# A change to a kernel

A Trainium2 kernel in Tile for eight cores. Each change is traced through the code before it is run; then its result is given, and at the end why.

## The inputs

From the reference program:

~~~python
D_MODEL = 1024
BATCH = 1
SEQ = 512
DEPTH = 1
DEC_BATCH = 1
DEC_SEQ = 1024
PAST_LEN = 128
GRID_W = 64
HGRN_HEADS = 4
HGRN_DK = 128
HGRN_DV = 128
HGRN_WIDTH = HGRN_HEADS * HGRN_DV
CHUNK = 64
NA_HEADS = 8
NA_DH = 64
NA_WIDTH = NA_HEADS * NA_DH
NA_KH_MAX = 8
NA_KW = 16
NA_QBLK = 16
NA_KBAND = 32
D_FF = 2816
EPS = 1e-6
IN_COLS = 5 * HGRN_WIDTH + 3 * NA_WIDTH
SPLITS = [HGRN_WIDTH, 2 * HGRN_WIDTH, 3 * HGRN_WIDTH, 4 * HGRN_WIDTH, 5 * HGRN_WIDTH,
          5 * HGRN_WIDTH + NA_WIDTH, 5 * HGRN_WIDTH + 2 * NA_WIDTH]
kernel_name = "hymba_hgrn2_natten_encoder"
_drawn_inputs = setup_float32
def setup_float32(seed: int = 0) -> dict:
    key = jax.random.key(0)
    ks = jax.random.split(key, 14)
    n = jax.random.normal
    return {
        "x_prompt": n(ks[0], (BATCH, SEQ, D_MODEL), jnp.float32),
        "x_sample": n(ks[1], (DEC_BATCH, DEC_SEQ, D_MODEL), jnp.float32),
        "norm_mix_w": 1.0 + 0.1 * n(ks[2], (DEPTH, D_MODEL), jnp.float32),
        "w_in": n(ks[3], (DEPTH, D_MODEL, IN_COLS), jnp.float32) * D_MODEL ** -0.5,
        "hgrn_lb": 0.5 * n(ks[4], (DEPTH + 1, 2, HGRN_WIDTH), jnp.float32),
        "hgrn_gnorm_w": 1.0 + 0.1 * n(ks[5], (DEPTH, HGRN_DV), jnp.float32),
        "na_q_norm_w": 1.0 + 0.1 * n(ks[6], (DEPTH, NA_DH), jnp.float32),
        "na_k_norm_w": 1.0 + 0.1 * n(ks[7], (DEPTH, NA_DH), jnp.float32),
        "na_rpb": 0.1 * n(ks[8], (DEPTH, NA_HEADS, 2 * NA_KH_MAX - 1, 2 * NA_KW - 1), jnp.float32),
        "w_out": n(ks[9], (DEPTH, D_MODEL, D_MODEL), jnp.float32) * D_MODEL ** -0.5,
        "norm_ffn_w": 1.0 + 0.1 * n(ks[10], (DEPTH, D_MODEL), jnp.float32),
        "w_gate": n(ks[11], (DEPTH, D_MODEL, D_FF), jnp.float32) * D_MODEL ** -0.5,
        "w_up": n(ks[12], (DEPTH, D_MODEL, D_FF), jnp.float32) * D_MODEL ** -0.5,
        "w_down": n(ks[13], (DEPTH, D_FF, D_MODEL), jnp.float32) * D_FF ** -0.5,
    }
def setup_float32(seed=0):
    import zlib
    import numpy as np
    out = dict(_drawn_inputs(seed))
    spreads = {}
    factors = {'hgrn_lb': 2.724, 'na_q_norm_w': 4.978, 'na_k_norm_w': 5.375, 'na_rpb': 5.641}
    for name, (base, spread) in spreads.items():
        noise = np.random.default_rng([zlib.crc32(name.encode()), seed]).standard_normal(out[name].shape)
        drawn = base * np.exp(spread * noise) if base else spread * noise
        out[name] = __import__('jax').numpy.asarray(drawn.astype(out[name].dtype))
    for name, factor in factors.items():
        out[name] = (out[name] * factor).astype(out[name].dtype)
    return out
def setup_inputs():
    return {k: jnp.asarray(v).astype(jnp.bfloat16) for k, v in setup_float32(0).items()}
~~~

## The kernel

This version passes the check below.

~~~python
import numpy as np
import ml_dtypes
import concourse.bass as bass
import concourse.tile as tile
from concourse import mybir
from concourse.kernels.custom_comms.mesh import (
    tile_mesh_allgather_device,
    tile_mesh_alltoall_device,
)
BF = mybir.dt.bfloat16
F32 = mybir.dt.float32
U16 = mybir.dt.uint16
ACT = mybir.ActivationFunctionType
ALU = mybir.AluOpType
AX = mybir.AxisListType
PSUM = bass.MemoryType.PSUM
GROUPS = [list(range(8))]
EPS = 1e-6
NEG = -1e30
D = 1024
KT = 8
DFF = 2816
NFF = DFF // 128
SIG_MIN = 4.54e-5
def input_shard_spec():
    eight = ("core_a", "core_b", "hbm")
    return {
        "na_rpb": (None, eight, None, None),
        "x_prompt": (None, eight, None),
        "x_sample": (None, eight, None),
    }
def _consts():
    ident = np.eye(128, dtype=np.float32)
    anti = ident[::-1].copy()
    blk = np.zeros((128, 128), np.float32)
    blk[:64, :64] = 1.0 / 64
    blk[64:, 64:] = 1.0 / 64
    ones_e = np.full((128, 128), 1.0 / 128, np.float32)
    ones_d = np.full((128, 128), 1.0 / 1024, np.float32)
    mats = np.concatenate([ident, anti, blk, ones_e, ones_d], axis=1)
    s = np.arange(128)[:, None]
    t = np.arange(128)[None, :]
    same = (s // 16) == (t // 16)
    mf = (same & (s <= t)).astype(np.uint16)
    mb = (same & (s >= t)).astype(np.uint16)
    masks = np.concatenate([np.tile(mf, (1, 2)), np.tile(mb, (1, 2))], axis=1)
    p = np.arange(128)[::-1]
    r, qc = p // 16, p % 16
    rowm, colm = [], []
    for rows, kr0, r0, nk in ((16, 0, 0, 12), (16, 4, 8, 12)):
        row_start = np.clip(r + r0 - 4, 0, rows - 8)
        kr = kr0 + np.arange(nk)
        rowok = (kr[None] >= row_start[:, None]) & (kr[None] < row_start[:, None] + 8)
        rowm.append(np.where(rowok, 0.0, NEG))
    for j in (0, 1, 3):
        kc = int(np.clip(j * 16 - 8, 0, 32)) + np.arange(32)
        w0 = np.clip(j * 16 + qc - 8, 0, 48)
        colok = (kc[None] >= w0[:, None]) & (kc[None] < w0[:, None] + 16)
        colm.append(np.where(colok, 0.0, NEG))
    namask = np.concatenate(rowm + colm, axis=1)
    bf = ml_dtypes.bfloat16
    return (mats.astype(bf), masks, namask.astype(bf))
def kernel(tc, ins, outs):
    nc = tc.nc
    mats_np, masks_np, namask_np = _consts()
    c_mats = nc.inline_tensor(mats_np, name="c_mats")
    c_masks = nc.inline_tensor(masks_np, name="c_masks")
    c_namask = nc.inline_tensor(namask_np, name="c_namask")
    tpad = nc.dram_tensor("tpad", [25 * 64], BF)
    x_in = [ins["x_prompt"], ins["x_sample"]]
    w_in = ins["w_in"]
    pid = nc.sync.partition_id()
    from contextlib import ExitStack
    with ExitStack() as es:
        cst = es.enter_context(tc.tile_pool(name="cst", bufs=1))
        ps = es.enter_context(tc.tile_pool(name="ps", bufs=1, space=PSUM))
        st3 = es.enter_context(tc.tile_pool(name="st3", bufs=1))
        def mm_tile(nm="mm"):
            return ps.tile([128, 512], F32, name=nm, tag="mm", bufs=3)
        def misc_tile(nm="misc"):
            return ps.tile([128, 512], F32, name=nm, tag="misc", bufs=2)
        def bf_tile(nm="trp"):
            return ps.tile([128, 1024], BF, name=nm, tag="misc", bufs=2)
        def nas_tile(nm="s_"):
            return ps.tile([128, 512], F32, name=nm, tag="nas", bufs=2)
        nat2 = ps.tile([128, 1024], BF, name="nat2")
        turn = [0]
        def nat_tile():
            turn[0] ^= 512
            return nat2[:, turn[0]:turn[0] + 512]
        mats = cst.tile([128, 640], BF, name="mats")
        nc.sync.dma_start(out=mats[:], in_=c_mats[:, :])
        ident, anti = mats[:, 0:128], mats[:, 128:256]
        blk, ones_e, ones_d = mats[:, 256:384], mats[:, 384:512], mats[:, 512:640]
        epst = cst.tile([128, 2], F32, name="epst")
        nc.vector.memset(epst[:, 0:1], EPS)
        nc.vector.memset(epst[:, 1:2], 1.0)
        eps_ap, one_ap = epst[:, 0:1], epst[:, 1:2]
        nc.scalar.preload_act_table_set("natural_log_exp_and_others")
        stage12 = ExitStack()
        hp = stage12.enter_context(tc.tile_pool(name="hp", bufs=1, side="right"))
        wk = stage12.enter_context(tc.tile_pool(name="wk", bufs=1, side="right"))
        late = ExitStack()
        wts = late.enter_context(tc.tile_pool(name="wts", bufs=1))
        wo = wts.tile([128, KT, D], BF, name="wo")
        CH = (6, 6, 6, 4)
        wgu = [wts.tile([128, KT, 2, CH[i] * 128], BF, name=f"wgu{i}") for i in range(2)]
        stage1_ = ExitStack()
        s1 = stage1_.enter_context(tc.tile_pool(name="s1", bufs=1))
        toks = [512, 1024]
        own = []
        for g in range(2):
            n = toks[g] // 8
            t = wk.tile([n, D], BF, name=f"own{g}", tag="D", bufs=2)
            nc.sync.dma_start(out=t[:], in_=x_in[g][0])
            own.append(t)
        wi = s1.tile([128, KT, 576], BF, name="wi")
        w_r = w_in[0].rearrange("(k p) c -> p k c", p=128)
        p64 = nc.sync.snap(pid * 64)
        pv = nc.sync.snap((pid >> 1) * 128)
        def load_w(c0, base, n, off):
            nc.sync.dma_start(out=wi[:, :, c0:c0 + n], in_=w_r[:, :, bass.ds(off + base, n)])
        tp = cst.tile([25, 64], BF, name="tp")
        nc.vector.memset(tp[:], NEG)
        nc.sync.dma_start(out=tp[5:20, 17:48], in_=ins["na_rpb"][0, 0])
        load_w(0, 512, 64, p64)
        load_w(64, 1024, 64, p64)
        load_w(128, 0, 64, p64)
        load_w(192, 2048, 64, p64)
        nc.sync.dma_start(out=tpad[:].rearrange("(a b) -> a b", b=64), in_=tp[:])
        bt = wk.tile([128, 16, 64], BF, name="bt", tag="S32", bufs=1)
        toep = bass.AP(tensor=tpad, offset=65, ap=[[64, 8], [1, 16], [1, 1024]])
        nc.sync.dma_start(out=bt[:].rearrange("p a b -> p (a b)"), in_=toep)
        nab = hp.tile([128, 120], BF, name="nab")
        nc.sync.dma_start(out=nab[:], in_=c_namask[:, :])
        nmw_b = cst.tile([128, 16], BF, name="nmw_b")
        nc.gpsimd.dma_start(out=nmw_b[:, 0:8], in_=ins["norm_mix_w"][0].rearrange("(k p) -> p k", p=128))
        rcv, xoT, hT, mine = [], [], [], []
        for g in range(2):
            n = toks[g] // 8
            rcv.append(st3.tile([128, 8, 2, n], BF, name=f"rcv{g}"))
            xoT.append(st3.tile([128, KT, n], BF, name=f"xoT{g}"))
            hT.append(s1.tile([128, 8, KT, n], BF, name=f"hT{g}"))
            mine.append(wk.tile([128, KT * n], BF, name=f"mine{g}", tag=("kst", "Sb")[g], bufs=1))
        keep = tc.keep_in_program_order
        wm = nas_tile("warm")
        def warm(count):
            for i in range(count):
                keep(nc.tensor.matmul(wm[:], lhsT=ident, rhs=mats[:, 0:512], start=True, stop=True))
        warm(5)
        for g in range(2):
            n = toks[g] // 8
            junk = wk.tile([n, D], BF, name=f"junk{g}", tag="sg", bufs=3)
            ss = hp.tile([n, 2], F32, name=f"ss{g}")
            tc.keep_in_program_order(nc.scalar.activation(junk[:], own[g][:], ACT.Square, accum_out=ss[:, 0:1]))
            nc.scalar.activation(ss[:, 1:2], ss[:, 0:1], ACT.Ln, bias=eps_ap[0:n], scale=1.0 / D)
            nc.scalar.activation(ss[:, 1:2], ss[:, 1:2], ACT.Exp, scale=-0.5)
            nc.vector.tensor_scalar(junk[:], own[g][:], ss[:, 1:2], None, ALU.mult)
            tp_ = bf_tile()
            for k in range(KT):
                keep(nc.tensor.transpose(tp_[:, k * n:(k + 1) * n], junk[:, k * 128:(k + 1) * 128], ident[0:n, 0:n]))
            warm(4 - 4 * g)
            nc.vector.tensor_tensor(mine[g][:].rearrange("p (k n) -> p k n", n=n),
                                    tp_[:, 0:KT * n].rearrange("p (k n) -> p k n", n=n),
                                    nmw_b[:, 0:8].unsqueeze(2).to_broadcast([128, KT, n]), ALU.mult)
            if g == 0:
                tc.keep_in_program_order(
                    nc.vector.tensor_copy(wi[0:1, :, 256:576:64], mine[0][0:1, 0:40].rearrange("p (k a) -> p k a", a=5)))
        load_w(256, 2560, 64, p64)
        load_w(320, 3072, 64, p64)
        load_w(384, 1536, 128, pv)
        load_w(512, 3584, 64, p64)
        hv = [hT[g][:].rearrange("p r k n -> p r (k n)") for g in range(2)]
        with tc.collective(replica_groups=GROUPS, shared_outs=hv, sems=2) as cc:
            for g in range(2):
                cc.remote_dma_broadcast_einops(hv[g], mine[g][:], remote_sem=cc.sems[g], repeat="R p f -> S p R f")
            for g in range(2):
                cc.wait_inc(cc.sems[g], 16, acquire=[hv[g]])
        for g in range(2):
            n = toks[g] // 8
            tp_ = bf_tile()
            for k in range(KT):
                keep(nc.tensor.transpose(tp_[:, k * n:(k + 1) * n], own[g][:, k * 128:(k + 1) * 128], ident[0:n, 0:n]))
            warm(3)
            nc.scalar.copy(xoT[g][:].rearrange("p k n -> p (k n)"), tp_[:, 0:KT * n])
        gp64 = nc.gpsimd.snap(nc.gpsimd.partition_id() * 64)
        vec_b = cst.tile([128, 4], BF, name="vec_b")
        nc.gpsimd.dma_start(out=vec_b[:, 0:1], in_=ins["hgrn_gnorm_w"][0].rearrange("(p o) -> p o", o=1))
        nc.gpsimd.dma_start(out=vec_b[0:64, 1:2], in_=ins["na_q_norm_w"][0].rearrange("(p o) -> p o", o=1))
        nc.gpsimd.dma_start(out=vec_b[64:128, 1:2], in_=ins["na_k_norm_w"][0].rearrange("(p o) -> p o", o=1))
        lb_src = ins["hgrn_lb"]
        for d in range(2):
            nc.gpsimd.dma_start(out=vec_b[d * 64:(d + 1) * 64, 2:4],
                              in_=lb_src[:, d, bass.ds(gp64, 64)].rearrange("l c -> c l"))
        vec = cst.tile([128, 4], F32, name="vec")
        tc.keep_in_program_order(nc.vector.tensor_copy(vec[:], vec_b[:]))
        gw = vec[:, 0:1]
        qkw = vec[:, 1:2]
        nc.vector.tensor_scalar(vec[0:64, 1:2], vec[0:64, 1:2], 0.125, None, ALU.mult)
        lbt = cst.tile([128, 5], F32, name="lbt")
        nc.vector.tensor_sub(lbt[:, 0:1], vec[:, 3:4], vec[:, 2:3])
        nc.scalar.activation(lbt[:, 0:1], lbt[:, 0:1], ACT.Exp)
        nc.vector.tensor_scalar(lbt[:, 1:2], lbt[:, 0:1], 1.0, None, ALU.add)
        nc.vector.reciprocal(lbt[:, 1:2], lbt[:, 1:2])
        nc.vector.tensor_scalar(lbt[:, 2:3], lbt[:, 1:2], -1.0, 1.0, ALU.mult, ALU.add)
        nc.vector.tensor_scalar(lbt[:, 3:4], lbt[:, 2:3], -1.0, None, ALU.mult)
        nc.vector.tensor_copy(lbt[0:64, 4:5], lbt[64:128, 3:4])
        oml, noml = lbt[:, 2:3], lbt[:, 3:4]
        sgn = cst.tile([128, 2], F32, name="sgn")
        for h, v in ((0, -1.0), (1, 1.0)):
            nc.vector.memset(sgn[h * 64:(h + 1) * 64, 0:1], v)
            nc.vector.memset(sgn[h * 64:(h + 1) * 64, 1:2], -v)
        sgk, sgq = sgn[:, 0:1], sgn[:, 1:2]
        scan0 = hp.tile([128, 4, 129], BF, name="scan0")
        nc.gpsimd.memset(scan0[:], 1.0)
        nc.gpsimd.memset(scan0[:, :, 0:1], 0.0)
        masks = hp.tile([128, 2, 256], U16, name="masks")
        land = cst.tile([1, 2], BF, name="land")
        gate = nc.sync.dma_start(out=land[:], in_=hT[1][0:1, 7, 7, 0:2])
        gate_cm = tc.issue_after(gate.ins)
        gate_cm.__enter__()
        wo_r = ins["w_out"][0].rearrange("(k p) c -> p k c", p=128)
        for k in range(0, KT, 2):
            nc.sync.dma_start(out=wo[:, k:k + 2, :], in_=wo_r[:, k:k + 2, :])
        nc.sync.dma_start(out=nmw_b[:, 8:16], in_=ins["norm_ffn_w"][0].rearrange("(k p) -> p k", p=128))
        wg_r = ins["w_gate"][0].rearrange("(k p) c -> p k c", p=128)
        wu_r = ins["w_up"][0].rearrange("(k p) c -> p k c", p=128)
        def load_gu(i, t):
            c0 = sum(CH[:i]) * 128
            n = CH[i] * 128
            for k in range(0, KT, 2):
                nc.sync.dma_start(out=t[:, k:k + 2, 0, :], in_=wg_r[:, k:k + 2, c0:c0 + n])
                nc.sync.dma_start(out=t[:, k:k + 2, 1, :], in_=wu_r[:, k:k + 2, c0:c0 + n])
        nc.sync.dma_start(out=masks[:].rearrange("p a b -> p (a b)"), in_=c_masks[:, :])
        load_gu(0, wgu[0])
        load_gu(1, wgu[1])
        gate_cm.__exit__(None, None, None)
        btj = {}
        for i, j in enumerate((0, 1, 3)):
            cofs = (16, 8, 8, 0)[j]
            btj[j] = hp.tile([128, 16, 32], BF, name=f"bt{j}")
            nc.gpsimd.tensor_tensor(btj[j][:], bt[:, :, cofs:cofs + 32],
                                    nab[:, 24 + i * 32:56 + i * 32].unsqueeze(1).to_broadcast([128, 16, 32]), ALU.add)
        btj[2] = btj[1]
        snd = [hp.tile([128, 8, 2, toks[g] // 8], BF, name=f"snd{g}") for g in range(2)]
        bands = (0, 8, 24, 32)
        KQt = []
        for l in (64, 32, 16):
            Kl = hp.tile([128, 4, 128], BF, name=f"K{l}")
            Ql = hp.tile([128, 4, 128], BF, name=f"Q{l}")
            Kv = Kl[:].rearrange("p c (b t) -> p (c b) t", t=2 * l)
            Qv = Ql[:].rearrange("p c (b t) -> p (c b) t", t=2 * l)
            nc.gpsimd.memset(Kv[0:64, :, l:], 0.0)
            nc.gpsimd.memset(Kv[64:128, :, :l], 0.0)
            nc.gpsimd.memset(Qv[0:64, :, :l], 0.0)
            nc.gpsimd.memset(Qv[64:128, :, l:], 0.0)
            KQt.append((Kl, Ql))
        Qd = hp.tile([128, 4, 2, 128], BF, name="Qd")
        nc.gpsimd.memset(Qd[0:64, :, 1, :], 0.0)
        nc.gpsimd.memset(Qd[64:128, :, 0, :], 0.0)
        bGs = []
        for i in range(2):
            bGs.append(hp.tile([128, 4, 128], BF, name=f"adb{i}"))
            nc.gpsimd.memset(bGs[i][:], 0.0)
        qnbs = []
        for i in range(3):
            qnbs.append(hp.tile([128, 4, 8, 16], BF, name=f"qnb{i}"))
            nc.gpsimd.memset(qnbs[i][64:128], 0.0)
        knt = [hp.tile([128, toks[g]], BF, name=f"kn{g}") for g in range(2)]
        for g in range(2):
            nc.gpsimd.memset(knt[g][64:128, :], 0.0)
        def stage1(g, G):
            T = toks[g]
            st = {}
            hs = hT[g]
            R0, R1 = (0, 8) if g == 0 else (4 * G, 4 * G + 4)
            nvb = hp.tile([64, 2, 4, 4, 32], BF, name=f"nvb{g}{G}", tag="nvb", bufs=2)
            qnb = qnbs[g + G]
            kn = knt[g][:, G * 512:(G + 1) * 512]
            vt = hp.tile([128, 4, 128], BF, name=f"vt{g}{G}")
            def proj(c0, m=128):
                p_ = mm_tile()
                for k in range(KT):
                    nc.tensor.matmul(p_[0:m, :], lhsT=wi[:, k, c0:c0 + m], rhs=hs[:, R0:R1, k, :],
                                     start=(k == 0), stop=(k == KT - 1))
                return p_
            def sigmoid(out, x):
                nc.scalar.activation(out, x, ACT.Exp, scale=-1.0)
                nc.scalar.activation(out, out, ACT.Ln, bias=one_ap)
                nc.scalar.activation(out, out, ACT.Exp, scale=-1.0)
            KK = hp.tile([128, 512], BF, name="KK", tag="KK", bufs=2)
            QQ = hp.tile([128, 512], BF, name="QQ", tag="QQ", bufs=2)
            p_ = proj(0)
            sg = wk.tile([128, 512], F32, name="sg", tag="sg", bufs=3)
            sigmoid(sg[:], p_[:])
            gs = wk.tile([128, 4, 129], F32, name="gs", tag="D", bufs=2)
            nc.gpsimd.memset(gs[0:64, :, 128:129], 0.0)
            nc.gpsimd.memset(gs[64:128, :, 0:1], 0.0)
            sg4 = sg[:].rearrange("p (c t) -> p c t", c=4)
            KK4 = KK[:].rearrange("p (c t) -> p c t", c=4)
            for h in range(2):
                hh = slice(h * 64, (h + 1) * 64)
                nc.vector.tensor_scalar(gs[hh, :, h:h + 128], sg4[hh], SIG_MIN, -1.0, ALU.max, ALU.add)
            for h in range(2):
                hh = slice(h * 64, (h + 1) * 64)
                nc.vector.tensor_scalar(KK4[hh], sg4[hh], SIG_MIN, -1.0, ALU.max, ALU.add)
            gsf = gs[:].rearrange("p c t -> p (c t)")
            nc.scalar.activation(gsf, gsf, ACT.Ln, bias=one_ap, scale=oml)
            B = hp.tile([128, 4, 129], F32, name="B", tag="B", bufs=2)
            nc.vector.tensor_tensor_scan(B[:].rearrange("p c t -> p (c t)"), scan0[:].rearrange("p c t -> p (c t)"),
                                         gs[:].rearrange("p c t -> p (c t)"), 0.0, ALU.mult, ALU.add)
            p_ = proj(128)
            sq = wk.tile([128, 512], F32, name="sq", tag="sg", bufs=3)
            sigmoid(sq[:], p_[:])
            qg = wk.tile([128, 512], BF, name="qg", tag="bfa", bufs=2)
            nc.vector.tensor_tensor(qg[:], sq[:], p_[:], ALU.mult)
            nc.vector.tensor_scalar(QQ[0:64], qg[0:64], lbt[0:64, 3:4], None, ALU.mult)
            nc.vector.tensor_scalar(QQ[64:128], qg[0:64], lbt[0:64, 4:5], None, ALU.mult)
            n = T // 8
            d0, dn = G * 512 // n, 512 // n
            nc.gpsimd.tensor_copy(snd[g][64:128, d0:d0 + dn, 1, :],
                                  qg[64:128, :].rearrange("p (a b) -> p a b", b=n))
            p_ = mm_tile()
            for c in range(4):
                cs = slice(c * 128, (c + 1) * 128)
                if g == 1:
                    for k in range(KT):
                        nc.tensor.matmul(p_[:, cs], lhsT=hs[:, R0 + c, k, :], rhs=wi[:, k, 384:512],
                                         start=(k == 0), stop=(k == KT - 1))
                else:
                    for k in range(KT):
                        for u in range(2):
                            nc.tensor.matmul(p_[u * 64:(u + 1) * 64, cs], lhsT=hs[:, 2 * c + u, k, :],
                                             rhs=wi[:, k, 384:512], start=(k == 0), stop=(k == KT - 1))
            nc.scalar.copy(vt[:].rearrange("p c e -> p (c e)"), p_[:])
            p_ = proj(256)
            sqk = wk.tile([128, 512], BF, name="sqk", tag="bfa", bufs=2)
            nc.scalar.activation(sqk[:], p_[:], ACT.Square)
            m_ = misc_tile()
            nc.tensor.matmul(m_[:], lhsT=blk, rhs=sqk[:], start=True, stop=True)
            rq = wk.tile([128, 512], F32, name="rq", tag="sg", bufs=3)
            nc.scalar.activation(rq[:], m_[:], ACT.Ln, bias=eps_ap)
            nc.scalar.activation(rq[:], rq[:], ACT.Exp, scale=-0.5)
            qn = wk.tile([64, 512], BF, name="qn", tag="bfa", bufs=2)
            nc.vector.scalar_tensor_tensor(qn[:], p_[0:64, :], qkw[0:64], rq[0:64, :],
                                           ALU.mult, ALU.mult)
            nc.vector.scalar_tensor_tensor(kn[0:64, :], p_[64:128, :], qkw[64:128], rq[64:128, :],
                                           ALU.mult, ALU.mult)
            nc.gpsimd.tensor_copy(qnb[0:64], qn[:].rearrange("p (r j c) -> p j r c", r=8, j=4))
            p_ = proj(512, 64)
            nvg = wk.tile([64, 512], BF, name="nvg", tag="bfa", bufs=2)
            nc.scalar.copy(nvg[:], p_[0:64, :])
            for j in range(4):
                nc.gpsimd.tensor_copy(nvb[:, :, j],
                                      nvg[:].rearrange("p (a r c) -> p a r c", r=4, c=64)[:, :, :, bands[j]:bands[j] + 32])
            return dict(KK=KK, QQ=QQ, B=B, vt=vt, nvb=nvb, qnb=qnb)
        def hg_state(g, G, s):
            KK, QQ, B, vt = s["KK"], s["QQ"], s["B"], s["vt"]
            etot = hp.tile([128, 4], F32, name=f"etot{g}{G}")
            Qs = hp.tile([128, 4, 128], BF, name="qst", tag="qst", bufs=2)
            B4 = B[:, :, 0:128]
            K4 = KK[:].rearrange("p (c t) -> p c t", c=4)
            Q4 = QQ[:].rearrange("p (c t) -> p c t", c=4)
            kst = wk.tile([128, 4, 128], BF, name="kst", tag="kst", bufs=1)
            E1 = wk.tile([128, 4, 128], BF, name="E1", tag="E", bufs=3)
            E2 = wk.tile([128, 4, 128], BF, name="E2", tag="E", bufs=3)
            D2 = wk.tile([128, 4, 128], F32, name="D2", tag="D", bufs=2)
            nc.gpsimd.tensor_tensor(D2[:], B[:, :, 128:129].to_broadcast([128, 4, 128]), B4, ALU.subtract)
            nc.scalar.activation(E1[:], B4, ACT.Exp)
            nc.vector.tensor_tensor(Qs[0:64], Q4[0:64], E1[0:64], ALU.mult)
            nc.gpsimd.tensor_tensor(kst[64:128], K4[64:128], E1[64:128], ALU.mult)
            nc.scalar.activation(E2[:], D2[:], ACT.Exp)
            nc.vector.tensor_tensor(kst[0:64], K4[0:64], E2[0:64], ALU.mult)
            nc.gpsimd.tensor_tensor(Qs[64:128], Q4[64:128], E2[64:128], ALU.mult)
            nc.scalar.activation(etot[:].unsqueeze(2), B[:, :, 128:129], ACT.Exp)
            tp_ = bf_tile()
            for c in range(4):
                nc.tensor.transpose(tp_[:, c * 128:(c + 1) * 128], kst[:, c, :], ident)
            kT = wk.tile([128, 4, 128], BF, name="kT", tag="kT", bufs=1)
            nc.scalar.copy(kT[:].rearrange("p c t -> p (c t)"), tp_[:, 0:512])
            u_ = mm_tile("u_")
            for c in range(4):
                nc.tensor.matmul(u_[:, c * 128:(c + 1) * 128], lhsT=kT[:, c, :], rhs=vt[:, c, :],
                                 start=True, stop=True)
            s.update(etot=etot, Qs=Qs, U=u_[:].rearrange("p (c e) -> p c e", c=4))
        def hg_intra(g, G, s):
            KK, QQ, B = s["KK"], s["QQ"], s["B"]
            B4 = B[:, :, 0:128]
            K4 = KK[:].rearrange("p (c t) -> p c t", c=4)
            Q4 = QQ[:].rearrange("p (c t) -> p c t", c=4)
            aG = hp.tile([128, 4, 128], BF, name="aof", tag="aof", bufs=2)
            bG = bGs[G]
            KQ = []
            for li, l in enumerate((64, 32, 16)):
                Kl, Ql = KQt[li]
                nb = 128 // (2 * l)
                Kv = Kl[:].rearrange("p c (b t) -> p (c b) t", t=2 * l)
                Qv = Ql[:].rearrange("p c (b t) -> p (c b) t", t=2 * l)
                QQv = QQ[:].rearrange("p (x t) -> p x t", t=2 * l)
                KKv = KK[:].rearrange("p (x t) -> p x t", t=2 * l)
                Dl = wk.tile([128, 4, nb, 2 * l], F32, name="Dl", tag="D", bufs=2)
                bv = B4.rearrange("p c (b t) -> p c b t", t=2 * l)
                nc.gpsimd.tensor_tensor(Dl[:], bv, bv[:, :, :, l:l + 1].to_broadcast([128, 4, nb, 2 * l]),
                                        ALU.subtract)
                El = wk.tile([128, 4 * nb, 2 * l], BF, name="El", tag="E", bufs=3)
                Dv = Dl[:].rearrange("p c b t -> p (c b) t")
                nc.scalar.activation(El[:, :, 0:l], Dv[:, :, 0:l], ACT.Exp, scale=-1.0)
                nc.scalar.activation(El[:, :, l:], Dv[:, :, l:], ACT.Exp)
                nc.vector.tensor_tensor(Kv[0:64, :, :l], KKv[0:64, :, :l], El[0:64, :, :l], ALU.mult)
                nc.vector.tensor_tensor(Kv[64:128, :, l:], KKv[64:128, :, l:], El[64:128, :, l:], ALU.mult)
                nc.vector.tensor_tensor(Qv[0:64, :, l:], QQv[0:64, :, l:], El[0:64, :, l:], ALU.mult)
                nc.vector.tensor_tensor(Qv[64:128, :, :l], QQv[64:128, :, :l], El[64:128, :, :l], ALU.mult)
                KQ.append((Kl, Ql))
            a_ = misc_tile("a_")
            Kl, Ql = KQ[0]
            for c in range(4):
                nc.tensor.matmul(a_[:, c * 128:(c + 1) * 128], lhsT=Kl[:, c, :], rhs=Ql[:, c, :],
                                 start=(c == 0), stop=False, skip_group_check=True)
            for li, l in ((1, 32), (2, 16)):
                Kl, Ql = KQ[li]
                w = 2 * l
                for c in range(4):
                    for b in range(128 // w):
                        nc.tensor.matmul(a_[b * w:(b + 1) * w, c * 128 + b * w:c * 128 + (b + 1) * w],
                                         lhsT=Kl[:, c, b * w:(b + 1) * w], rhs=Ql[:, c, b * w:(b + 1) * w],
                                         start=False, stop=(l == 16), skip_group_check=True)
            nc.scalar.copy(aG[:].rearrange("p c t -> p (c t)"), a_[:])
            Dd = wk.tile([128, 4, 8, 16], F32, name="Dd", tag="D", bufs=2)
            bv = B4.rearrange("p c (b t) -> p c b t", t=16)
            s['last_pool'] = nc.gpsimd.tensor_tensor(Dd[:], bv, bv[:, :, :, 8:9].to_broadcast([128, 4, 8, 16]), ALU.subtract)
            Ek = wk.tile([128, 4, 128], BF, name="Ek", tag="E", bufs=3)
            Eq = wk.tile([128, 4, 128], BF, name="Eq", tag="E", bufs=3)
            Dd4 = Dd[:].rearrange("p c b t -> p c (b t)")
            nc.scalar.activation(Ek[:], Dd4, ACT.Exp, scale=sgk)
            nc.scalar.activation(Eq[:], Dd4, ACT.Exp, scale=sgq)
            Kd = wk.tile([128, 4, 128], BF, name="Kd", tag="Kd", bufs=1)
            nc.vector.tensor_tensor(Kd[:], K4, Ek[:], ALU.mult)
            nc.vector.tensor_tensor(Qd[0:64, :, 0, :], Q4[0:64], Eq[0:64], ALU.mult)
            nc.vector.tensor_tensor(Qd[64:128, :, 1, :], Q4[64:128], Eq[64:128], ALU.mult)
            for h in range(2):
                d_ = misc_tile("d_")
                for c in range(2):
                    nc.tensor.matmul(d_[:, c * 256:(c + 1) * 256], lhsT=Kd[:, h * 2 + c, :],
                                     rhs=Qd[:, h * 2 + c].rearrange("p a t -> p (a t)"), start=True, stop=True)
                dv = d_[:].rearrange("p (c a t) -> p c a t", c=2, a=2)
                mv = masks[:].rearrange("p a (c t) -> p a c t", c=2)
                nc.vector.copy_predicated(aG[:, h * 2:h * 2 + 2, :], mv[:, 0], dv[:, :, 0, :])
                nc.vector.copy_predicated(bG[:, h * 2:h * 2 + 2, :], mv[:, 1], dv[:, :, 1, :])
            s.update(aG=aG, bG=bG)
        def hg_chain(g, gs_):
            T = toks[g]
            NG = T // 512
            nt = T // 128
            S32 = wk.tile([128, nt, 128], F32, name=f"S32{g}", tag="S32", bufs=1)
            Sb = wk.tile([128, nt, 128], BF, name=f"Sb{g}", tag="Sb", bufs=1)
            nc.gpsimd.memset(S32[0:64, 0, :], 0.0)
            nc.gpsimd.memset(S32[64:128, nt - 1, :], 0.0)
            for c in range(nt - 1):
                nc.vector.scalar_tensor_tensor(S32[0:64, c + 1, :], S32[0:64, c, :], gs_[c // 4]["etot"][0:64, c % 4:c % 4 + 1],
                                               gs_[c // 4]["U"][0:64, c % 4, :], ALU.mult, ALU.add)
                r = nt - 1 - c
                nc.vector.scalar_tensor_tensor(S32[64:128, r - 1, :], S32[64:128, r, :], gs_[r // 4]["etot"][64:128, r % 4:r % 4 + 1],
                                               gs_[r // 4]["U"][64:128, r % 4, :], ALU.mult, ALU.add)
            return S32, Sb
        def hg_out(g, gs_, st_):
            S32, Sb = st_
            T = toks[g]
            NG = T // 512
            n = T // 8
            for G in range(NG):
                nc.gpsimd.tensor_copy(Sb[:, G * 4:(G + 1) * 4], S32[:, G * 4:(G + 1) * 4])
                o_ = misc_tile("o_")
                for c in range(4):
                    cc = G * 4 + c
                    sl = o_[:, c * 128:(c + 1) * 128]
                    nc.tensor.matmul(sl, lhsT=gs_[G]['vt'][:, c, :], rhs=gs_[G]['aG'][:, c, :], start=True, stop=False)
                    nc.tensor.matmul(sl, lhsT=gs_[G]['vt'][:, c, :], rhs=gs_[G]['bG'][:, c, :], start=False, stop=False)
                    nc.tensor.matmul(sl, lhsT=Sb[:, cc, :], rhs=gs_[G]['Qs'][:, c, :], start=False, stop=True)
                d0, dn = G * 512 // n, 512 // n
                nc.scalar.copy(snd[g][:, d0:d0 + dn, 0, :], o_[:].rearrange("p (a b) -> p a b", b=n))
        def na_prep(g):
            vb = hp.tile([128, toks[g] // 256, 4, 64], BF, name=f"vb{g}", tag="vb", bufs=1)
            return vb
        def na_block(g, gs_, vb, rb):
            T = toks[g]
            n = T // 8
            kn4 = knt[g][:].rearrange("p (r c) -> p r c", c=64)
            for rg in ((0, 1) if g == 0 else ((0, 1, 2), (3,))[rb]):
                tp_ = nat_tile()
                for j in range(4):
                    nc.tensor.transpose(tp_[:, j * 64:(j + 1) * 64],
                                        gs_[rg // 2]['nvb'][:, rg % 2, j].rearrange("p r c -> p (r c)"), ident[0:64, 0:64])
                (nc.vector.tensor_copy if g == 0 else nc.scalar.copy)(vb[:, rg].rearrange("p a b -> p (a b)"), tp_[:, 0:256])
            s4 = snd[g][:].rearrange("p d a n -> p a d n")
            rpd = n // 64
            items = [(rb, j) for j in range(4)]
            live = {}
            def geo(rb):
                return (8, 0, 0) if g == 0 else ((12, 0, 1), (12, 4, 2))[rb]
            def na_scores(i):
                rb, j = items[i]
                nk, kr0, gi = geo(rb)
                N = nk * 32
                s_ = nas_tile()
                nc.tensor.matmul(s_[:, 0:N], lhsT=gs_[rb]['qnb'][:, j].rearrange("p r c -> p (r c)"),
                                 rhs=kn4[:, kr0:kr0 + nk, bands[j]:bands[j] + 32], start=True, stop=False)
                krs = (4, 4, 0)[gi]
                s3 = s_[:, 0:N].rearrange("p (a b) -> p a b", b=32)
                if gi:
                    nc.tensor.matmul(s3, lhsT=anti, start=False, stop=False,
                                     rhs=nab[:, (gi - 1) * 12:gi * 12].unsqueeze(2).to_broadcast([128, 12, 32]))
                nc.tensor.matmul(s3, lhsT=anti, rhs=btj[j][:, krs:krs + nk, :], start=False, stop=True)
                st = wk.tile([128, 4], F32, name="st", tag="st", bufs=4)
                nc.vector.tensor_reduce(st[:, 0:1], s_[:, 0:N], AX.X, ALU.max, negate=True)
                pt = wk.tile([128, 384], BF, name="pt", tag="pt", bufs=3)
                nc.scalar.activation(pt[:, 0:N], s_[:, 0:N], ACT.Exp, bias=st[:, 0:1], accum_out=st[:, 1:2])
                nc.vector.reciprocal(st[:, 2:3], st[:, 1:2])
                nc.vector.tensor_scalar(pt[:, 0:N], pt[:, 0:N], st[:, 2:3], None, ALU.mult)
                live[i] = pt
            def na_trans(i):
                nk, _, _ = geo(items[i][0])
                pt = live[i]
                tp_ = nat_tile()
                for b in range(nk // 4):
                    nc.tensor.transpose(tp_[:, b * 128:(b + 1) * 128], pt[:, b * 128:(b + 1) * 128], ident)
                pT = wk.tile([128, 384], BF, name="pT", tag="pT", bufs=2)
                (nc.vector.tensor_copy if g == 0 else nc.scalar.copy)(pT[:, 0:nk * 32], tp_[:, 0:nk * 32])
                live[i] = pT, tp_
            def na_out(i):
                rb, j = items[i]
                nk, kr0, _ = geo(rb)
                pT, tp_ = live[i]
                o_ = tp_.bitcast(F32)[:, 0:128]
                for b in range(nk // 4):
                    nc.tensor.matmul(o_[0:64, 0:128], lhsT=vb[:, kr0 // 4 + b, j, :], rhs=pT[:, b * 128:(b + 1) * 128],
                                     start=(b == 0), stop=(b == nk // 4 - 1))
                src = o_[0:64, 0:128].rearrange("p (d r c) -> p d r c", r=rpd, c=16)
                dst = s4[0:64, 1, rb * 8 // rpd:(rb + 1) * 8 // rpd, :].rearrange(
                    "p d (r c) -> p d r c", c=64)[:, :, :, j * 16:(j + 1) * 16]
                nc.scalar.copy(dst, src)
            for i in range(5):
                if i < 4:
                    na_scores(i)
                if i >= 1:
                    na_trans(i - 1)
                    na_out(i - 1)
        def a2a(g):
            tile_mesh_alltoall_device(
                tc, rcv[g][:].rearrange("p r a n -> p r (a n)"), snd[g][:].rearrange("p s a n -> p s (a n)"),
                "R P S F -> S P R F", replica_groups=GROUPS)
        def s3_out(g, pool, fill0=None, fill1=None, fill2=None):
            n = toks[g] // 8
            R = rcv[g]
            R4 = R[:].rearrange("p (h e) a n -> p e a h n", e=2)
            fa = pool.tile([128, 8, n], F32, name=f"fa{g}", tag="fab", bufs=2)
            osum, rs = fa[:, 0:4, :], fa[:, 4:8, :]
            fb = pool.tile([128, 16, n], BF, name=f"fb{g}", tag="fab", bufs=2)
            nacat, gcat, sq, onT = (fb[:, i * 4:(i + 1) * 4, :] for i in range(4))
            d1 = nc.vector.tensor_tensor(osum, R4[:, 0, 0], R4[:, 1, 0], ALU.add)
            a1 = nc.scalar.activation(sq, osum, ACT.Square)
            m_ = misc_tile()
            first_mm = nc.tensor.matmul(m_[:, 0:4 * n], lhsT=ones_e, rhs=sq.rearrange("p h n -> p (h n)"), start=True, stop=True)
            nc.gpsimd.tensor_copy(gcat[0:64], R4[64:128, 0, 1])
            nc.gpsimd.tensor_copy(gcat[64:128], R4[64:128, 1, 1])
            (nc.vector.tensor_copy if g else nc.scalar.copy)(nacat[0:64], R4[0:64, 0, 1])
            nc.scalar.copy(nacat[64:128], R4[0:64, 1, 1])
            rsf = rs.rearrange("p h n -> p (h n)")
            nc.scalar.activation(rsf, m_[:, 0:4 * n], ACT.Ln, bias=eps_ap)
            a1 = nc.scalar.activation(rsf, rsf, ACT.Exp, scale=-0.5)
            nc.vector.scalar_tensor_tensor(osum, osum, gw, gcat, ALU.mult, ALU.mult)
            d1 = nc.vector.tensor_tensor(onT, osum, rs, ALU.mult)
            cat = [onT[:, h, :] for h in range(4)] + [nacat[:, h, :] for h in range(4)]
            x2 = pool.tile([128, KT, n], F32, name=f"x2{g}")
            x2b = xoT[g]
            sq2 = pool.tile([128, KT, n], BF, name=f"sq2{g}")
            per = min(512 // n, KT)
            pss = [(nas_tile if g else mm_tile)() for q in range(KT // per)]
            def out_proj(ks):
                for dt in range(KT):
                    for k in ks:
                        r = nc.tensor.matmul(pss[dt // per][:, dt % per * n:(dt % per + 1) * n],
                                             lhsT=wo[:, k, dt * 128:(dt + 1) * 128], rhs=cat[k],
                                             start=(k == 4 and dt % per == 0), stop=(k == 3), skip_group_check=True)
                return r
            if fill0:
                fill0((a1, d1))
            out_proj((4, 5, 6, 7))
            last = out_proj((0, 1, 2, 3))
            if fill1:
                fill1((last, a1, d1))
            x2w = pool.tile([128, KT, n], BF, name=f"x2w{g}", tag="fab", bufs=2)
            for q in range(KT // per):
                p_ = pss[q]
                sl = slice(q * per, (q + 1) * per)
                d1 = nc.vector.tensor_tensor(x2[:, sl, :], p_[:, 0:per * n].rearrange("p (k n) -> p k n", n=n),
                                             xoT[g][:, sl, :], ALU.add)
                nc.scalar.activation(sq2[:, sl, :], x2[:, sl, :], ACT.Square)
                nc.gpsimd.tensor_tensor(x2w[:, sl, :], x2[:, sl, :],
                                        nmw_b[:, 8 + q * per:8 + (q + 1) * per].unsqueeze(2).to_broadcast([128, per, n]),
                                        ALU.mult)
            m_ = misc_tile()
            for k in range(KT):
                last = nc.tensor.matmul(m_[:, 0:n], lhsT=ones_d, rhs=sq2[:, k, :], start=(k == 0), stop=(k == KT - 1))
            r2 = pool.tile([128, n], F32, name=f"r2{g}")
            nc.scalar.activation(r2[:], m_[:, 0:n], ACT.Ln, bias=eps_ap)
            a1 = nc.scalar.activation(r2[:], r2[:], ACT.Exp, scale=-0.5)
            h2 = (pool if g else st3).tile([128, KT, n], BF, name=f"h2{g}")
            for q in range(KT // per):
                sl = slice(q * per, (q + 1) * per)
                d1 = nc.vector.tensor_tensor(h2[:, sl], x2w[:, sl], r2[:].unsqueeze(1).to_broadcast([128, per, n]), ALU.mult)
            if fill2:
                fill2((last, a1, d1))
            if g:
                nc.gpsimd.tensor_copy(x2b[:], x2[:])
            ac = (pool if g else st3).tile([128, NFF, n], BF, name=f"ac{g}")
            return h2, ac, x2
        def s3_gu(g, pool, st, chunks):
            n = toks[g] // 8
            h2, ac, _ = st
            per = 512 // n
            for ci in chunks:
                for jl in range(0, CH[ci], per):
                    m = min(per, CH[ci] - jl)
                    j0 = sum(CH[:ci]) + jl
                    pg = mm_tile()
                    pu = misc_tile("pu") if g else mm_tile()
                    for a_, pp in ((0, pg), (1, pu)):
                        for i in range(m):
                            for k in range(KT):
                                nc.tensor.matmul(pp[:, i * n:(i + 1) * n],
                                                 lhsT=wgu[ci][:, k, a_, (jl + i) * 128:(jl + i + 1) * 128],
                                                 rhs=h2[:, k, :], start=(k == 0), stop=(k == KT - 1))
                    M = m * n
                    av = ac[:, j0:j0 + m, :].rearrange("p j n -> p (j n)")
                    if g:
                        sl_ = pool.tile([128, 512], BF, name="silu", tag="silu", bufs=2)
                        nc.scalar.activation(sl_[:, 0:M], pg[:, 0:M], ACT.Silu)
                        nc.vector.tensor_tensor(av, sl_[:, 0:M], pu[:, 0:M], ALU.mult)
                    else:
                        sl_ = pool.tile([128, 512], F32, name="silu", tag="fab", bufs=2)
                        nc.scalar.activation(sl_[:, 0:M], pg[:, 0:M], ACT.Exp, scale=-1.0)
                        nc.scalar.activation(sl_[:, 0:M], sl_[:, 0:M], ACT.Ln, bias=one_ap)
                        nc.scalar.activation(sl_[:, 0:M], sl_[:, 0:M], ACT.Exp, scale=-1.0)
                        nc.vector.tensor_tensor(sl_[:, 0:M], sl_[:, 0:M], pg[:, 0:M], ALU.mult)
                        nc.vector.tensor_tensor(av, sl_[:, 0:M], pu[:, 0:M], ALU.mult)
        P0 = stage1(0, 0)
        S0 = stage1(1, 0)
        hg_state(0, 0, P0)
        cP = hg_chain(0, [P0])
        hg_intra(0, 0, P0)
        vbP = na_prep(0)
        na_block(0, [P0], vbP, 0)
        hg_out(0, [P0], cP)
        tc.hold_ready_signals(GROUPS, P0['last_pool'].ins)
        a2a(0)
        S1 = stage1(1, 1)
        stage1_.close()
        st3p = late.enter_context(tc.tile_pool(name="st3p", bufs=1, reuse_waits="tile"))
        wg3 = late.enter_context(tc.tile_pool(name="wg3", bufs=1, reuse_waits="tile"))
        wupx = ExitStack()
        wup = wupx.enter_context(tc.tile_pool(name="wup", bufs=1, reuse_waits="tile"))
        wgu.append(wup.tile([128, KT, 2, CH[2] * 128], BF, name="wgu2"))
        gate = nc.sync.dma_start(out=land[:], in_=rcv[0][0:1, 7, 1, 0:2])
        wgu.append(wg3.tile([128, KT, 2, CH[3] * 128], BF, name="wgu3"))
        with tc.issue_after(gate.ins):
            load_gu(2, wgu[2])
            load_gu(3, wgu[3])
        hg_state(1, 0, S0)
        hg_state(1, 1, S1)
        cS = hg_chain(1, [S0, S1])
        vbS = na_prep(1)
        P3 = s3_out(0, st3p)
        hg_intra(1, 0, S0)
        na_block(1, [S0, S1], vbS, 0)
        na_block(1, [S0, S1], vbS, 1)
        hg_intra(1, 1, S1)
        hg_out(1, [S0, S1], cS)
        tc.hold_ready_signals(GROUPS, S0['last_pool'].ins)
        a2a(1)
        s3_gu(0, st3p, P3, (0,))
        gate = nc.sync.dma_start(out=land[:], in_=snd[1][0:1, 7, 0, 0:2])
        stage12.close()
        wdp = es.enter_context(tc.tile_pool(name="wdp", bufs=1, side="right", reuse_waits="tile"))
        wd_r = ins["w_down"][0].rearrange("(k p) c -> p k c", p=128)
        wd = []
        for h in range(2):
            wd.append(wdp.tile([128, NFF, 512], BF, name=f"wd{h}"))
            with tc.issue_after(gate.ins):
                for k in range(0, NFF, 4):
                    k1 = min(k + 4, NFF)
                    nc.sync.dma_start(out=wd[h][:, k:k1, :], in_=wd_r[:, k:k1, h * 512:(h + 1) * 512])
        def fill(chunks):
            def f(after):
                with ExitStack() as q:
                    for a in after:
                        q.enter_context(tc.issue_after(a.ins))
                    s3_gu(0, st3p, P3, chunks)
            return f
        S3 = s3_out(1, wdp, fill((1,)), fill((3,)), fill((2,)))
        s3_gu(1, wdp, S3, (0, 1, 2))
        wupx.close()
        finp = ExitStack()
        fp = finp.enter_context(tc.tile_pool(name="fp", bufs=1, reuse_waits="tile"))
        yP = fp.tile([64, 8, D], BF, name="yP")
        ysP = fp.tile([64, D], BF, name="ysP")
        with tc.collective(replica_groups=GROUPS, shared_outs=[yP[:]], sems=1) as cc:
            p_ = mm_tile()
            for dt in range(KT):
                for j in range(NFF):
                    nc.tensor.matmul(p_[:, dt * 64:(dt + 1) * 64], rhs=P3[1][:, j, :],
                                     lhsT=wd[dt // 4][:, j, dt % 4 * 128:(dt % 4 + 1) * 128],
                                     start=(j == 0), stop=(j == NFF - 1))
            yT = fp.tile([128, 512], BF, name="yT")
            nc.vector.tensor_tensor(yT[:], p_[:], P3[2][:].rearrange("p k n -> p (k n)"), ALU.add)
            tp_ = bf_tile()
            for dt in range(KT):
                nc.tensor.transpose(tp_[0:64, dt * 128:(dt + 1) * 128], yT[:, dt * 64:(dt + 1) * 64], ident)
            nc.vector.tensor_copy(ysP[:], tp_[0:64, :])
            cc.remote_dma_broadcast_einops(yP[:], ysP[:], remote_sem=cc.sems[0], repeat="R p f -> S p R f")
            cc.wait_inc(cc.sems[0], 16, acquire=[yP[:]])
        nc.sync.dma_start(out=outs[0][0].rearrange("(r p) f -> p r f", p=64), in_=yP[:])
        finp.close()
        s3_gu(1, wdp, S3, (3,))
        late.close()
        fin = es.enter_context(tc.tile_pool(name="fin", bufs=1, reuse_waits="tile"))
        yS = [fin.tile([128, 8, 256], BF, name=f"yS{q}") for q in range(4)]
        with tc.collective(replica_groups=GROUPS, shared_outs=[y[:] for y in yS], sems=4) as cc:
            def down(psl, g, c0, n):
                ac = S3[1]
                for j in range(NFF):
                    nc.tensor.matmul(psl, lhsT=ac[:, j, :], rhs=wd[c0 // 512][:, j, c0 % 512:c0 % 512 + n],
                                     start=(j == 0), stop=(j == NFF - 1))
                    if j == 0:
                        for i in range(n // 128):
                            nc.tensor.matmul(psl[:, i * 128:(i + 1) * 128], lhsT=xoT[g][:, c0 // 128 + i, :], rhs=ident,
                                             start=False, stop=False, skip_group_check=True)
            for q in range(4):
                p_ = mm_tile()
                down(p_[:, 0:256], 1, q * 256, 256)
                ys = fin.tile([128, 256], BF, name=f"ysS{q}")
                nc.vector.tensor_copy(ys[:], p_[:, 0:256])
                cc.remote_dma_broadcast_einops(yS[q][:], ys[:], remote_sem=cc.sems[q], repeat="R p f -> S p R f")
            for q in range(4):
                cc.wait_inc(cc.sems[q], 16, acquire=[yS[q][:]])
                nc.sync.dma_start(out=outs[1][0].rearrange("(r p) f -> p r f", p=128)[:, :, q * 256:(q + 1) * 256],
                                  in_=yS[q][:])
~~~

## The check

Each version is built for the chip and then run in the instruction-level simulator with its race detector on. The run must end, and the outputs must be finite and agree with the reference within bounds. A version can fail by a data race, a semaphore race, a deadlock, NaN or inf, wrong values, a read of memory that it has not written, or a refusal by the build. The simulator fills memory that was never written with NaN and refuses most reads of bytes that still belong to an earlier tile. Tile gives a tile its slot at its first write; tiles of one tag take their slots in the order in which the code first writes them, while other ready work may be reordered; a deadlock over slots is found when the kernel is built.

## Change 1, to the kernel above

~~~diff
--- before.py
+++ after.py
@@ -354,9 +354,9 @@
                 nc.gpsimd.tensor_copy(nvb[:, :, j],
                                       nvg[:].rearrange("p (a r c) -> p a r c", r=4, c=64)[:, :, :, bands[j]:bands[j] + 32])
             return dict(KK=KK, QQ=QQ, B=B, vt=vt, nvb=nvb, qnb=qnb)
+        ets = [hp.tile([128, toks[g] // 128], F32, name=f"etot{g}") for g in range(2)]
         def hg_state(g, G, s):
             KK, QQ, B, vt = s["KK"], s["QQ"], s["B"], s["vt"]
-            etot = hp.tile([128, 4], F32, name=f"etot{g}{G}")
             Qs = hp.tile([128, 4, 128], BF, name="qst", tag="qst", bufs=2)
             B4 = B[:, :, 0:128]
             K4 = KK[:].rearrange("p (c t) -> p c t", c=4)
@@ -372,17 +372,16 @@
             nc.scalar.activation(E2[:], D2[:], ACT.Exp)
             nc.vector.tensor_tensor(kst[0:64], K4[0:64], E2[0:64], ALU.mult)
             nc.gpsimd.tensor_tensor(Qs[64:128], Q4[64:128], E2[64:128], ALU.mult)
-            nc.scalar.activation(etot[:].unsqueeze(2), B[:, :, 128:129], ACT.Exp)
+            nt = toks[g] // 128
+            et = ets[g]
+            nc.scalar.activation(et[0:64, 4 * G:4 * G + 4].unsqueeze(2), B[0:64, :, 128:129], ACT.Exp)
+            nc.scalar.activation(et[64:128, nt - 4 * G - 4:nt - 4 * G].unsqueeze(2), B[64:128, ::-1, 128:129], ACT.Exp)
             tp_ = bf_tile()
             for c in range(4):
                 nc.tensor.transpose(tp_[:, c * 128:(c + 1) * 128], kst[:, c, :], ident)
-            kT = wk.tile([128, 4, 128], BF, name="kT", tag="kT", bufs=1)
+            kT = wk.tile([128, 4, 128], BF, name="kT", tag="kT", bufs=2)
             nc.scalar.copy(kT[:].rearrange("p c t -> p (c t)"), tp_[:, 0:512])
-            u_ = mm_tile("u_")
-            for c in range(4):
-                nc.tensor.matmul(u_[:, c * 128:(c + 1) * 128], lhsT=kT[:, c, :], rhs=vt[:, c, :],
-                                 start=True, stop=True)
-            s.update(etot=etot, Qs=Qs, U=u_[:].rearrange("p (c e) -> p c e", c=4))
+            s.update(Qs=Qs, kT=kT)
         def hg_intra(g, G, s):
             KK, QQ, B = s["KK"], s["QQ"], s["B"]
             B4 = B[:, :, 0:128]
@@ -448,34 +447,37 @@
                 nc.vector.copy_predicated(bG[:, h * 2:h * 2 + 2, :], mv[:, 1], dv[:, :, 1, :])
             s.update(aG=aG, bG=bG)
         def hg_chain(g, gs_):
-            T = toks[g]
-            NG = T // 512
-            nt = T // 128
+            nt = toks[g] // 128
             S32 = wk.tile([128, nt, 128], F32, name=f"S32{g}", tag="S32", bufs=1)
             Sb = wk.tile([128, nt, 128], BF, name=f"Sb{g}", tag="Sb", bufs=1)
-            nc.gpsimd.memset(S32[0:64, 0, :], 0.0)
-            nc.gpsimd.memset(S32[64:128, nt - 1, :], 0.0)
-            for c in range(nt - 1):
-                nc.vector.scalar_tensor_tensor(S32[0:64, c + 1, :], S32[0:64, c, :], gs_[c // 4]["etot"][0:64, c % 4:c % 4 + 1],
-                                               gs_[c // 4]["U"][0:64, c % 4, :], ALU.mult, ALU.add)
-                r = nt - 1 - c
-                nc.vector.scalar_tensor_tensor(S32[64:128, r - 1, :], S32[64:128, r, :], gs_[r // 4]["etot"][64:128, r % 4:r % 4 + 1],
-                                               gs_[r // 4]["U"][64:128, r % 4, :], ALU.mult, ALU.add)
-            return S32, Sb
-        def hg_out(g, gs_, st_):
-            S32, Sb = st_
+            nc.gpsimd.memset(S32[:, 0, :], 0.0)
+            for i in range(nt - 1):
+                if i % 4 == 0:
+                    u_ = mm_tile("u_")
+                    for m in range(i, min(i + 4, nt - 1)):
+                        for h, c in ((0, m), (1, nt - 1 - m)):
+                            hh = slice(h * 64, (h + 1) * 64)
+                            nc.tensor.matmul(u_[hh, (m - i) * 128:(m - i + 1) * 128], lhsT=gs_[c // 4]["kT"][:, c % 4, hh],
+                                             rhs=gs_[c // 4]["vt"][:, c % 4, :], start=True, stop=True)
+                nc.vector.scalar_tensor_tensor(S32[:, i + 1, :], S32[:, i, :], ets[g][:, i:i + 1],
+                                               u_[:, i % 4 * 128:(i % 4 + 1) * 128], ALU.mult, ALU.add)
+                if i % 4 == 2:
+                    nc.gpsimd.tensor_copy(Sb[:, i - 2:i + 2], S32[:, i - 2:i + 2])
+            return Sb
+        def hg_out(g, gs_, Sb):
             T = toks[g]
             NG = T // 512
             n = T // 8
+            nt = T // 128
             for G in range(NG):
-                nc.gpsimd.tensor_copy(Sb[:, G * 4:(G + 1) * 4], S32[:, G * 4:(G + 1) * 4])
                 o_ = misc_tile("o_")
                 for c in range(4):
                     cc = G * 4 + c
                     sl = o_[:, c * 128:(c + 1) * 128]
                     nc.tensor.matmul(sl, lhsT=gs_[G]['vt'][:, c, :], rhs=gs_[G]['aG'][:, c, :], start=True, stop=False)
                     nc.tensor.matmul(sl, lhsT=gs_[G]['vt'][:, c, :], rhs=gs_[G]['bG'][:, c, :], start=False, stop=False)
-                    nc.tensor.matmul(sl, lhsT=Sb[:, cc, :], rhs=gs_[G]['Qs'][:, c, :], start=False, stop=True)
+                    nc.tensor.matmul(sl, lhsT=Sb[0:64, cc, :], rhs=gs_[G]['Qs'][0:64, c, :], start=False, stop=False)
+                    nc.tensor.matmul(sl, lhsT=Sb[64:128, nt - 1 - cc, :], rhs=gs_[G]['Qs'][64:128, c, :], start=False, stop=True)
                 d0, dn = G * 512 // n, 512 // n
                 nc.scalar.copy(snd[g][:, d0:d0 + dn, 0, :], o_[:].rearrange("p (a b) -> p a b", b=n))
         def na_prep(g):
@@ -667,12 +669,12 @@
             load_gu(3, wgu[3])
         hg_state(1, 0, S0)
         hg_state(1, 1, S1)
+        vbS = na_prep(1)
         cS = hg_chain(1, [S0, S1])
-        vbS = na_prep(1)
         P3 = s3_out(0, st3p)
-        hg_intra(1, 0, S0)
         na_block(1, [S0, S1], vbS, 0)
         na_block(1, [S0, S1], vbS, 1)
+        hg_intra(1, 0, S0)
         hg_intra(1, 1, S1)
         hg_out(1, [S0, S1], cS)
         tc.hold_ready_signals(GROUPS, S0['last_pool'].ins)
~~~

### Trace

1. Diff hunks in order.
 - `ets`: two hp tiles, [128,4] and [128,8] F32, replacing the per-call `etot{g}{G}`.
 - `hg_state`: two Exp activations fill `et`, one reading `B[64:128, ::-1, 128:129]`. Tag "kT" goes from 1 to 2 bufs. The `u_` matmuls leave, and `kT` is handed on.
 - `hg_chain`: one memset of `S32[:, 0, :]`, half-width matmuls into an mm tile `u_`, one 128-partition update per step, and `Sb` copies inside the loop.
 - `hg_out`: the `Sb` copy is removed. One K=128 matmul becomes two K=64 matmuls, on partitions 0:64 and 64:128, into the same `sl` of `o_` (tag misc).
 - Call order: `na_prep(1)` moves before `hg_chain`, and `hg_intra(1, 0, S0)` moves after both `na_block` calls.

2. Is the reversed decay placed correctly? The backward half needs column i to hold the decay of chunk nt-1-i.
 - For g=1, G=0: the destination is columns 4:8. Reversed B supplies chunks 3,2,1,0, so column 4 holds chunk 3 = 8-1-4, and column 7 holds chunk 0.
 - For G=1: columns 0:4 hold chunks 7,6,5,4.
 - For g=0: columns 0:4 hold chunks 3..0.
 - The forward half writes 4G:4G+4 in plain order. Both halves fill all nt columns before the chain reads them. The shapes are [64,4,1] on both sides, in and out on the same partitions. A negative step lies in a free dimension, which an element step can carry; the printed lines do not show how the builder slices it.

3. Is the recurrence preserved?
 - Old backward: `S32[64:128, r-1]` = S[r]*etot[r] + U[r]. With r = nt-1-i, the new row i holds the state for chunk nt-1-i, so row i+1 uses `ets` column i and U of chunk nt-1-i.
 - The matmul pair list `(0, m), (1, nt-1-m)` puts chunk m in rows 0:64 and chunk nt-1-m in rows 64:128, at column block m-i.
 - Trips for nt=8: i=0 fills m=0..3 of `u_`; i=3 reads block 3; i=4 takes a new tile and fills m=4..6; i=6 reads block 2. For nt=4 only m=0..2 are filled and only blocks 0..2 are read. No unwritten block is read.

4. Do the `start=True` writes into one `u_` bank damage each other? Each block is a single start-and-stop group, so clearing written-bits loses no partial sum. Rows 0:64 and 64:128 are different column tiles over all 128 contraction rows; different column tiles may write one bank on disjoint partitions. The data therefore stands when VectorE reads it.

5. Are `Sb` and `S32` complete? At i=2 the copy covers rows 0..3, and row 3 was written on that trip. At i=6 it covers rows 4..7, with row 7 just written. For nt=4 the single copy at i=2 covers all four rows. The one memset covers both halves' initial row 0. `hg_out` reads row cc for the forward half and row nt-1-cc for the backward half, which matches step 3.

6. Can the slot changes deadlock?
 - "kT" with two slots: P0 takes one, S0 the other, and S1 waits for P0's, whose last reader is `hg_chain(0, [P0])`, written long before.
 - mm has three slots: the second `u_` of the g=1 chain can use another slot, and the old two simultaneous U tiles are gone.
 - `Sb1` follows `Sb0`, last read in `hg_out(0)`. `S32` of g=1 follows the g=0 copy.
 - The extra kT slot costs 1 KiB per partition, a small growth.

7. Does moving `hg_intra(1, 0)` later strand anything? `aG` and `bG` are still set before `hg_out(1)`. `S0['last_pool']` is set before `hold_ready_signals` reads it. `na_prep(1)` only declares a tile, and its first write comes in `na_block`. `KK`, `QQ` and `B` of S0 simply live longer, with no third claimant for their tags between. Nothing breaks here.

8. What about the split in `hg_out`? The lines are:
 `lhsT=Sb[0:64, cc, :], rhs=gs_[G]['Qs'][0:64, c, :], start=False, stop=False`
 `lhsT=Sb[64:128, nt - 1 - cc, :], rhs=gs_[G]['Qs'][64:128, c, :], start=False, stop=True`
 The first contracts over partitions 0:64 and the second over 64:128. The Trainium skill's TensorE page takes the row tile from where lhsT and rhs start in SBUF. These are row tiles 0 and 64, with 64 rows each and no row in common. Both write all 128 partitions of the same 128 columns of one `o_` bank.

9. Does anything order those two writes? For g=0, c=0 the queue holds vt·aG (128 rows), vt·bG (128 rows), Sb low (rows 0:64), Sb high (rows 64:128), all to `sl` = columns 0:128. The two halves are adjacent on the queue. No other engine's instruction lies between them, and no semaphore can arise, as both run on TensorE. The page on PSUM in the Trainium skill says different row tiles may not access one bank at the same time and that software must synchronise them. It reports a collision error at four or more fp32 columns, and here there are 128. The TensorE page says matmuls on distinct row groups start about 4 ns apart, against roughly 50 ns or more for 128 columns, so the accesses overlap. Tile gives two TensorE instructions queue order only, which does not cover different row tiles.

10. Does in-order completion close step 9? The TensorE page says matmuls complete in program order, but that concerns starts and ends; both streams are live in between. The next chunk's vt matmul uses all rows and is not part of the pair. The same pair repeats for c=0..3 in all three `o_` tiles, so the conflict does not depend on a rare schedule.

11. Did a high row tile exist elsewhere before? `qnb` and `kn` are zeroed in 64:128 and contracted over 128 rows; the K and Q tiles are contracted over 128 rows too; the old `Sb` matmul used 128 rows. The 64-row transposes start at partition 0 only. The change alone creates disjoint row tiles writing one bank.

12. Weighing: the index algebra, state layout and slots hold. The fault found is the pair of concurrent row-tile writes in `hg_out`, met first in `hg_out(0, [P0], cP)`. The residual doubts are whether the detector models row-tile overlap and whether the reversed slice is accepted. The forecast is a PSUM bank conflict reported as a data race.

Verdict before the run: it fails with a data race (chance of passing: 27 in 100).

### Result

The version failed with a data race.

~~~text
concourse.bass_interp.WorkerRaceCondition: Worker process crashed during simulation: 1 (exit code 1), 2 (exit code 1), 3 (exit code 1), 4 (exit code 1), 5 (exit code 1), 6 (exit code 1), 7 (exit code 1), 8 (exit code 1)
Worker 1 raised bass_rust.PsumBankConflict: PSUM bank conflict (core 0): PE WRITE(o__779) and the earlier PE WRITE(o__779) both use PSUM bank 4, partitions 0-31, and nothing orders them: the earlier instruction is PE instruction #554 and engine PE is only synchronized with PE instructions through #520. PSUM collision: two Tensor Engine matmuls from different row tiles (stationary operands at SBUF partitions 0 and 64, tiling mode 64x128) write the same PSUM bank quadrant (partitions 0-127 and 0-127) without ordering. The PE array runs different row tiles of one tiling mode concurrently; on trn2 [cut]
Prior Instruction I-782 :  PE Matmult out=[dt.float32@o__779_set:[[512, 128], [1, 128]]] in=[dt.bfloat16@qst_591_set:[[512, 64], [1, 128]], dt.bfloat16@Sb0_613_set:[[512, 64], [1, 128]]] start_tensor_calc=False stop_tensor_calc=False tile_size=(64, 128) tile_position=(0, 0) ldweights=False  layer=timed_kernel
Current Instruction I-783 :  PE Matmult out=[dt.float32@o__779_set:[[512, 128], [1, 128]]] in=[dt.bfloat16@qst_591_set+32768:[[512, 64], [1, 128]], dt.bfloat16@Sb0_613_set+33152:[[512, 64], [1, 128]]] start_tensor_calc=False stop_tensor_calc=True tile_size=(64, 128) tile_position=(64, 0) ldweights=False  layer=timed_kernel
Prior Instruction Traceback:
File "kernel.py", line 655, in kernel
hg_out(0, [P0], cP)
File "kernel.py", line 479, in hg_out
nc.tensor.matmul(sl, lhsT=Sb[0:64, cc, :], rhs=gs_[G]['Qs'][0:64, c, :], start=False, stop=False)
~~~

## Trying a fix

Steps 8 and 9 already found this: PE instructions I-782 and I-783 are the `Sb[0:64, cc, :]` and `Sb[64:128, nt - 1 - cc, :]` matmuls, tile positions (0, 0) and (64, 0), both writing `o__779` in bank 4. A repair must supply one 128-row contraction, so `Sb` needs chunk order in both halves.

~~~diff
--- before.py
+++ after.py
@@ -463,5 +463,7 @@
                                                u_[:, i % 4 * 128:(i % 4 + 1) * 128], ALU.mult, ALU.add)
                 if i % 4 == 2:
-                    nc.gpsimd.tensor_copy(Sb[:, i - 2:i + 2], S32[:, i - 2:i + 2])
+                    nc.gpsimd.tensor_copy(Sb[0:64, i - 2:i + 2], S32[0:64, i - 2:i + 2])
+                    for m in range(i - 2, i + 2):
+                        nc.vector.tensor_copy(Sb[64:128, nt - 1 - m, :], S32[64:128, m, :])
             return Sb
         def hg_out(g, gs_, Sb):
@@ -469,5 +471,4 @@
             NG = T // 512
             n = T // 8
-            nt = T // 128
             for G in range(NG):
                 o_ = misc_tile("o_")
@@ -477,6 +478,5 @@
                     nc.tensor.matmul(sl, lhsT=gs_[G]['vt'][:, c, :], rhs=gs_[G]['aG'][:, c, :], start=True, stop=False)
                     nc.tensor.matmul(sl, lhsT=gs_[G]['vt'][:, c, :], rhs=gs_[G]['bG'][:, c, :], start=False, stop=False)
-                    nc.tensor.matmul(sl, lhsT=Sb[0:64, cc, :], rhs=gs_[G]['Qs'][0:64, c, :], start=False, stop=False)
-                    nc.tensor.matmul(sl, lhsT=Sb[64:128, nt - 1 - cc, :], rhs=gs_[G]['Qs'][64:128, c, :], start=False, stop=True)
+                    nc.tensor.matmul(sl, lhsT=Sb[:, cc, :], rhs=gs_[G]['Qs'][:, c, :], start=False, stop=True)
                 d0, dn = G * 512 // n, 512 // n
                 nc.scalar.copy(snd[g][:, d0:d0 + dn, 0, :], o_[:].rearrange("p (a b) -> p a b", b=n))
~~~

Every `o_` matmul now contracts over 128 rows, so no two row tiles meet in its bank. The reversed rows are placed while copying: for nt=8, m=0..3 fill rows 7..4 and m=4..7 fill rows 3..0; for nt=4 all four are filled. No tile grows. The `u_` writes differ only in column tile. The remaining risk is a second fault hidden behind this one, such as the later `hg_intra` order, which outweighs the small risk of the added copies. Chance of passing: 84 in 100.

The patched version passed the check.

The run confirms that the patched version ends in the simulator with outputs within bounds; it was not run on a chip. The patch cures the fault: one 128-row product per chunk again. That a repair must supply one 128-row contraction was too strong: giving each row tile its own PSUM tile, hence its own bank, and adding the two results afterwards would also keep the writes apart. It gives up the 64-row split in `hg_out` and the single copy per four rows, now one Pool copy and four Vector copies. The decays, `u_` products and joint chain stay. No hunk was tested alone.

## Why change 1 failed

The deciding rule is on the PSUM page of the Trainium skill: two TensorE writes from different row tiles of one tiling mode may not meet in one bank quadrant unless software synchronises them. Queue order does not do that, and Tile adds nothing to it. Before the change one product over all 128 rows took both halves of `Sb`, so no second row tile existed. A chip would be harmed: the page reports error 1004 at four or more fp32 columns, here 128.

The trace in hindsight. Steps 8 and 9 decided it and hold. The run bears out step 12's place of first meeting, `hg_out(0, [P0], cP)`. Of the two doubts left in step 12, the first is settled, since the detector does model row-tile overlap. The second is settled for build and simulator, since the program with `B[64:128, ::-1, 128:129]` was built and simulated, and the patched version keeps that line. The trace named no second fault, and the patched version met none in the check.

To carry over. When a matmul is split along its contraction rows, check the start partitions of the stationary operands: the writes of two row tiles of one tiling mode into one PSUM bank quadrant are not kept apart by the PE queue, even inside one accumulation group.
